# A change to a kernel

A Trainium2 kernel in Tile. Each change is traced through the code before it is run; then its result is given, and at the end why.

## The inputs

From the reference program:

~~~python
D_MODEL = 1024
BATCH = 1
SEQ = 512
DEPTH = 2
CHUNK = 64
N_MIXERS = 2
HEAD_SIZE = 64
N_HEADS = D_MODEL // HEAD_SIZE
D_FF = 4 * D_MODEL
CONV_WIDTH = 3
D_DECAY_LORA = 64
D_AAA_LORA = 64
D_MV_LORA = 32
D_GATE_LORA = 160
N_CONV_LAYERS = (DEPTH + 1) // 2
N_RWKV_LAYERS = DEPTH // 2
N_VRES = max(N_RWKV_LAYERS - 1, 0)
N_MOD = 6
NORM_EPS = 1e-6
GN_EPS = 64e-5
N_A_LAYERS = DEPTH // 2
N_B_LAYERS = DEPTH - N_A_LAYERS
GDN_HEADS = 8
GDN_DK = 128
GDN_DV = 128
GDN_KDIM = GDN_HEADS * GDN_DK
GDN_VDIM = GDN_HEADS * GDN_DV
QKV_DIM = 2 * GDN_KDIM + GDN_VDIM
GDN_PROJ_DIM = QKV_DIM + GDN_VDIM + 2 * GDN_HEADS
CONV_WIDTH_2 = 4
SB_HEADS = 8
SB_DH = D_MODEL // SB_HEADS
SB_DIM = SB_HEADS * SB_DH
Q_BLOCK = 128
D_FF_2 = -(-8 * D_MODEL // (3 * 256)) * 256
EPS = 1e-6
_drawn_inputs = setup_inputs
def setup_inputs(seed=0):
    out = dict(first_inputs(seed))
    for name, value in second_inputs(seed + 1).items():
        if name != "x":
            out[name + "_2"] = value
    return out
def setup_inputs(seed=0):
    import zlib
    import numpy as np
    out = dict(_drawn_inputs(seed))
    spreads = {}
    factors = {'rw_w1': 8.0,
     'rw_w2': 8.0,
     'rw_a0': 7.363,
     'rw_a1': 7.137,
     'rw_a2': 7.176,
     'rw_k_k': 2.97,
     'rw_ln_w': 7.011,
     'rw_ln_b': 8.0,
     'attn_norm_2': 5.245,
     'ffn_norm_2': 5.213,
     'gdn_o_gain_2': 8.0,
     'kv_norm_2': 24.507,
     'k_gain_2': 24.186,
     'sb_q_gain_2': 23.656}
    for name, (base, spread) in spreads.items():
        noise = np.random.default_rng([zlib.crc32(name.encode()), seed]).standard_normal(out[name].shape)
        drawn = base * np.exp(spread * noise) if base else spread * noise
        out[name] = __import__('jax').numpy.asarray(drawn.astype(out[name].dtype))
    for name, factor in factors.items():
        out[name] = (out[name] * factor).astype(out[name].dtype)
    return out
~~~

## The kernel

This version passes the check below. Parts that the changes do not touch are left out, as marked.

~~~python
from contextlib import ExitStack
import numpy as np
import concourse.bass as bass
import concourse.tile as tile
from concourse import mybir
from concourse._compat import with_exitstack
F32 = mybir.dt.float32
F32R = mybir.dt.float32r
AF = mybir.ActivationFunctionType
ALU = mybir.AluOpType
P = 128
S = 512
D = 1024
KD = 8
# ... lines 15 to 33 left out
VEC = {n: i * KD for i, n in enumerate(_vec_names())}
NVEC = len(VEC) * KD
VEC_OG = NVEC
VEC_KG = NVEC + 1
VEC_QG = NVEC + 2
NVEC += 3
CST = {}
_c = 0
# ... lines 42 to 48 stand in the diff
NCST = _c
def _consts():
    c = np.zeros((P, NCST), np.float32)
    i = np.arange(P)
    def put(n, a):
        o, w = CST[n]
        c[:, o:o + w] = a
    blk = (i[:, None] // 64) == (i[None, :] // 64)
    put("ident", np.eye(P))
    put("bd1", blk)
    put("hsel", blk[:, ::64])
    put("bdc", np.eye(P) - blk / 64.0)
    put("bdm", blk / 64.0)
    put("strict_bd", blk & (i[:, None] < i[None, :]))
    put("incl_st", (i[:, None] % 64) <= i[None, :64])
    put("addm", np.where(i[None, :] >= i[:, None], 0.0, NEG))
# ... lines 65 to 74 stand in the diff
    kt = k // P
    return np.ascontiguousarray(w.reshape(kt, P, m // bc, bc).transpose(2, 1, 0, 3)).reshape(m // bc, P, kt * bc)
def _cols(*ws, width=P):
    n = ws[0].shape[1] // width
    return np.concatenate([w[:, j * width:(j + 1) * width] for j in range(n) for w in ws], axis=1)
def _feat(v):
    return np.asarray(v).reshape(KD, P).T
def layout(I):
    I = {k: np.asarray(v) for k, v in I.items()}
    A = {}
    A["x"] = np.ascontiguousarray(I["x"][0].T.reshape(KD, P, S).transpose(1, 0, 2))
    vec = np.zeros((P, NVEC), np.float32)
    def put(n, v):
        vec[:, VEC[n]:VEC[n] + KD] = _feat(v)
# ... lines 89 to 126 left out
        sl = slice(m * P, (m + 1) * P)
# ... lines 128 to 154 left out
NRAW = 4
NSPL = 2
PSB = {"mm": 2, "pA": 2, "pB": 2, "pC": 1, "pO": 1}
class Ctx:
    pass
class Kern:
    def __init__(self, ctx, tc, A, out):
        self.ctx, self.tc, self.nc, self.A, self.out = ctx, tc, tc.nc, A, out
        self.const = ctx.enter_context(tc.tile_pool(name="const", bufs=1))
        self.wp = ctx.enter_context(tc.tile_pool(name="wp", bufs=3))
        self.pp = ctx.enter_context(tc.tile_pool(name="pp", bufs=1, space=bass.MemoryType.PSUM))
# ... lines 166 to 179 left out
    def C(self, n):
        if n in self.fill:
            return self.fill[n][:, :]
        o, w = CST[n]
        return self.cst[:, o:o + w]
    def V(self, n, k=None):
        o = VEC[n]
        return self.vec[:, o:o + KD] if k is None else self.vec[:, o + k:o + k + 1]
    def phase(self, name):
        st = ExitStack()
        self.tmp = st.enter_context(self.tc.tile_pool(name="t" + name, bufs=2))
        return st
    def t(self, pool, tag, shape=(P, S), dt=F32, bufs=None):
        if tag in ("c0", "c1", "c2"):
            bufs = 1
        return pool.tile(list(shape), dt, tag=tag, name=tag, bufs=bufs)
    def ps(self, tag):
        return self.pp.tile([P, S], F32, tag=tag, name=tag, bufs=PSB[tag])
    def psa(self, tag="pA"):
        return self.ps("pA")
    def psm(self):
        return self.ps("mm")
    def wstream(self, src, kt=KD):
        nc = self.nc
        for ap in src:
            raw = self.t(self.wp, "raw", (P, KD, P), F32, NRAW)
            rv = raw[:, :kt, :]
            nc.sync.dma_start(rv, ap.rearrange("p (k c) -> p k c", k=kt))
            yield self.wsplit(rv, kt)
    def wsplit(self, rv, kt=KD, n=P):
        hi = self.t(self.wp, "whi", (P, KD, P), F32R, NSPL)[:, :kt, :n]
        lo = self.t(self.wp, "wlo", (P, KD, P), F32R, NSPL)[:, :kt, :n]
        self.split(rv, hi, lo)
        return hi, lo
    def mm(self, w, ahi, alo, ps=None, kt=KD, start=True, stop=True, msz=P):
        nc = self.nc
        hi, lo = w
# ... lines 217 to 227 left out
        ps = [self.psm(), self.psm()]
# ... lines 229 to 234 left out
    def tiles(self, ws, n, ahi, alo):
        for p in self.mm2(ws, ahi, alo):
            yield p
        for _ in range(n - 2):
            yield self.mm(next(ws), ahi, alo)
    def pmul(self, out, a, b, op=ALU.mult):
        self.nc.gpsimd.tensor_tensor(out, a, b, op)
# ... lines 242 to 245 left out
        hi = [self.t(pool, f"{tag}h{k}", (P, S), F32R, bufs) for k in range(n)]
        lo = [self.t(pool, f"{tag}l{k}", (P, S), F32R, bufs) for k in range(n)]
# ... lines 248 to 252 left out
        self.last_act = nc.scalar.activation(e, c, AF.Silu)
# ... lines 254 to 258 left out
        for kk in range(2):
# ... lines 260 to 268 left out
        ps = self.psa("adaps")
# ... lines 270 to 274 left out
        for _ in range(n):
# ... lines 276 to 286 left out
    def rstd(self, ps, eps, out=None, scale=-0.5, tag="t1"):
        nc = self.nc
        l = self.t(self.tmp, tag)
        nc.scalar.activation(l, ps, AF.Ln, bias=self.C(eps))
        r = out if out is not None else self.t(self.tmp, "t2" if tag == "t1" else "c2")
        nc.scalar.activation(r, l, AF.Exp, scale=scale)
        return r
# ... lines 294 to 296 left out
        nc.scalar.activation(t, r, AF.Square, scale=float(np.sqrt(0.5)))
        nc.vector.scalar_tensor_tensor(t, ps, eps, t, ALU.add, ALU.mult)
        nc.vector.scalar_tensor_tensor(r, t, 1.5, r, ALU.subtract, ALU.mult, reverse0=True)
        return r
    def norm_rstd(self, out=None):
        ps = self.psa("normps")
# ... lines 303 to 307 left out
        sh, sc = self.mod[i][3 * j], self.mod[i][3 * j + 1]
        G = self.t(self.tmp, "G", (P, KD))
        nc.vector.scalar_tensor_tensor(G, sc, 1.0, self.V(f"norm_g{i}{j}"), ALU.add, ALU.mult)
        hi, lo = (None, None) if keep is not None else self.acts(pool, tag)
# ... lines 312 to 321 left out
        hi, lo = self.acts(pool, tag)
# ... lines 323 to 326 left out
    def add_x(self, ps, m, gate=None, last=None):
# ... lines 328 to 335 left out
        nc, A = self.nc, self.A
# ... lines 337 to 370 left out
        ws = self.tiles(self.wstream([self.A[name][b] for b in range(8)]), 8, yh, yl)
# ... lines 372 to 374 left out
    def out_proj2(self, name, pool, tag, Y, gate=None):
        src = self.A[name]
# ... lines 377 to 383 left out
        raw = self.t(self.wp, "raw", (P, KD, P), F32, NRAW)
        self.nc.sync.dma_start(raw, src[:, :, n * P:].rearrange("b p c -> p b c"))
        hi, lo = self.wsplit(raw)
# ... lines 387 to 391 left out
        nc, A = self.nc, self.A
# ... lines 393 to 419 left out
            down(3, prev)
    def table(self, after=None, name="natural_log_exp_and_others"):
        if after is None:
            self.nc.scalar.preload_act_table_set(name)
# ... lines 424 to 499 stand in the diff
                self.rwkv_proj(pool, scr, mr, nrm)
            yk = outer.enter_context(tc.tile_pool(name="ry", bufs=1))
            Y = [self.t(yk, f"y{k}") for k in range(KD)]
            with self.phase("rb"), tc.tile_pool(name="rb", bufs=1) as pool:
                self.table(self.last_act)
                omk = self.t(pool, "omk", (P, KD))
                nc.vector.tensor_scalar(omk, self.V("k_a"), -1.0, 1.0, ALU.mult, ALU.add)
                one65 = self.t(pool, "one65", (P, 8, 65))
# ... lines 508 to 522 stand in the diff
    def rwkv_proj(self, pool, scr, mr, nrm):
        nc, A = self.nc, self.A
        tt, stt, ts = nc.vector.tensor_tensor, nc.vector.scalar_tensor_tensor, nc.vector.tensor_scalar
        act = nc.scalar.activation
        def T(tag, shape=(P, S), bufs=1):
            return self.t(pool, tag, shape, F32, bufs)
        rr = self.norm_rstd()
        sh, scl = self.mod[1][0], self.mod[1][1]
        G = self.t(self.tmp, "G", (P, KD))
# ... lines 532 to 549 left out
        def lora(j, c0, ns, ps, start=True, stop=True):
# ... lines 551 to 570 left out
        def kout(m, ps):
# ... lines 572 to 574 left out
            sq = self.t(self.tmp, "t0")
            act(sq, t, AF.Square, scale=self.V("k_k", m))
            pk = self.psa()
            for c in range(4):
                nc.tensor.matmul(pk[:, 2 * c:2 * c + 2], sq[:, c * P:(c + 1) * P], self.C("hsel"), start=True, stop=True)
            ts(nrm[:, m, :], pk[:, 0:8], 1e-24, None, ALU.max)
        def w2(m, c0):
            raw = self.t(self.wp, "raw", (P, KD, P), F32, NRAW).rearrange("p k c -> p (k c)")[:, :256]
            nc.sync.dma_start(raw, A["l2"][m][:, c0:c0 + 256])
# ... lines 584 to 589 stand in the diff
                ps = self.psa("lo2")
# ... lines 591 to 597 stand in the diff
            ps = self.psa("lo2")
            for q, (a, b) in enumerate(((wh, Tg[0]), (wh, Tg[1]), (wl, Tg[0]))):
                nc.tensor.matmul(ps, a[:, 0:P], b, start=q == 0, stop=False)
            nc.vector.tensor_copy(wh[64:96, P:], wl[64:96, P:].bitcast(F32))
            nc.tensor.matmul(ps, wh[0:96, P:], Tg2[0:96, :], start=False, stop=True)
            t = self.t(self.tmp, "t2")
# ... lines 604 to 606 left out
        ws = self.tiles(self.wstream(wk), 8, *mr)
        for m in range(2):
            kout(m, next(ws))
        pw = self.ps("pB")
        lora(1, 0, (P,), (pw,), stop=False)
        kout(2, next(ws))
        lora(4, P, (P,), (pw,), start=False)
        kout(3, next(ws))
        Tw, Ta = small(AF.Tanh, pw[0:64, :]), small(AF.Copy, pw[64:P, :])
        pg, pg2 = self.ps("pB"), self.ps("pC")
# ... lines 617 to 625 left out
        nc.scalar.copy(Tg2[0:32, :], t[0:32, :])
        nc.scalar.copy(Tg2[64:96, :], t[0:32, :])
        tt(Tg2[32:64, :], t[0:32, :], Tg2[0:32, :].bitcast(F32), ALU.subtract)
        mix(3, mv)
        for m in range(5, 8):
            lora2(2 * m - 10)
            lora2(2 * m - 9)
# ... lines 633 to 639 stand in the diff
        for m in range(KD):
            t = self.t(self.tmp, "t2")
# ... lines 642 to 791 stand in the diff
                                                                   space=bass.MemoryType.DRAM) as dp:
            rb = self.t(pool, "rfin")
            self.norm_rstd(rb)
            fa = self.t(pool, "fa", (P, KD))
            nc.vector.tensor_tensor(fa, self.V("final_g"), self.V("attn_norm0"), ALU.mult)
            ah, al = self.gained(pool, lambda k: fa[:, k:k + 1], "a")
# ... lines 798 to 800 left out
            r12 = self.t(pool, "r12")
# ... lines 802 to 813 left out
                nc.tensor.matmul(pt[:, c * 16:(c + 1) * 16], ab[:, c * P:(c + 1) * P], self.C("ident")[:16, :16],
                                 start=True, stop=True)
# ... lines 816 to 827 left out
            pt = self.psa("gt")
# ... lines 829 to 831 left out
            ngc = self.t(pool, "ngc", (P, 4, 8))
            gc = pt[:, 0:32].rearrange("p (c h) -> p c h", c=4)
            nc.scalar.activation(ngc, gc, AF.Copy, scale=-1.0)
            kdc = self.t(pool, "kdc", (P, 4, 8))
            nc.vector.tensor_tensor(kdc, pt[:, 32:64].rearrange("p (c h) -> p c h", c=4), ngc, ALU.add)
            nc.scalar.activation(kdc, kdc, AF.Exp)
            pr = self.psa("gr")
            for c in range(4):
                nc.tensor.matmul(pr[0:8, c * P:(c + 1) * P], g[:, c, :], self.C("tri_incl"), start=True, stop=True)
            gcr = self.t(pool, "gcr", (8, S))
            nc.scalar.copy(gcr, pr[0:8, :])
            ber = self.t(pool, "ber", (8, S))
            self.sigmoid(ber, ab[0:8, :])
            rows = dp.tile([2, 8, S], F32, name="rows")
            nc.sync.dma_start(rows[0], gcr)
# ... lines 847 to 859 stand in the diff
        e = self.t(pool, tag, shape)
        nc.scalar.activation(e, z, AF.Abs)
        nc.scalar.activation(e, e, AF.Exp, scale=-1.0)
        nc.scalar.activation(e, e, AF.Ln, bias=self.C("one"))
        nc.vector.scalar_tensor_tensor(out, z, 0.0, e, ALU.max, ALU.add)
        return e
    def sigmoid(self, e, c, eng=None):
        nc = self.nc
        n = e.shape[0]
        (eng or nc.gpsimd).tensor_scalar(e, c, -40.0, None, ALU.max)
        nc.scalar.activation(e, e, AF.Exp, scale=-1.0)
        nc.scalar.activation(e, e, AF.Ln, bias=self.C("one")[:n])
        nc.scalar.activation(e, e, AF.Exp, scale=-1.0)
    def silu(self, pool, c):
# ... lines 874 to 880 stand in the diff
            return self.t(pool, tag, shape, F32, bufs)
        def v3(a):
            return a.rearrange("p (c t) -> p c t", c=4)
        gcb, beb = T("gcb"), T("beb")
        nc.sync.dma_start(gcb, rows[0, hd:hd + 1, :].to_broadcast([P, S]))
        nc.sync.dma_start(beb, rows[1, hd:hd + 1, :].to_broadcast([P, S]))
# ... lines 887 to 890 left out
        for c in range(4):
            nc.scalar.activation(Dm[:, c * P:(c + 1) * P], gcb[:, c * P:(c + 1) * P], AF.Exp,
                                 bias=ngc[:, c, hd:hd + 1])
        s = {}
        for t in "qkv":
# ... lines 896 to 904 left out
            if t != "v":
# ... lines 906 to 909 left out
                rr = self.rstd(pn, "eps6")
                stt(c, c, 128.0 ** -0.5 if t == "q" else 1.0, rr, ALU.mult, ALU.mult)
        ps = self.mm(next(ws), ah, al)
# ... lines 913 to 918 left out
        LT, At = T("LT"), T("At", bufs=2)
        pk, pq = self.psa("pk"), self.psa("pq")
        for c in range(4):
            sl = slice(c * P, (c + 1) * P)
            nc.tensor.matmul(pk[:, sl], k[:, sl], kb[:, sl], start=True, stop=True)
            nc.tensor.matmul(pq[:, sl], k[:, sl], q[:, sl], start=True, stop=True)
        tt(At, pq, Dm, ALU.mult)
        tt(v3(Dm), v3(Dm), self.C("strict")[:, None, :].to_broadcast([P, 4, P]), ALU.mult)
        stt(LT, pk, -1.0, Dm, ALU.mult, ALU.mult)
        pk, pv = self.psa("pkt"), self.psa("pvt")
# ... lines 929 to 936 stand in the diff
            nc.scalar.activation(bv[:, sl], pv[:, sl], AF.Copy, scale=beta[:, c, hd:hd + 1])
# ... lines 938 to 944 stand in the diff
            sl = slice(c * P, (c + 1) * P)
            pp = self.ps("pC")
            pr, pu, pS = pp[:, 0:P], pp[:, P:2 * P], pp[:, 2 * P:3 * P]
            if c > 0:
                nc.tensor.matmul(pr, ke[:, sl], Sst, start=True, stop=True)
                rhs = T("rhs", (P, P), 2)
                tt(rhs, bv[:, sl], pr, ALU.subtract)
# ... lines 952 to 954 left out
            U = T("U", (P, P), 2)
            nc.scalar.copy(U, pu)
            if c < 3:
                nc.tensor.matmul(pS, kd[:, sl], U, start=True, stop=True)
                Sn = T("S", (P, P), 2)
# ... lines 960 to 970 left out
        sq = self.t(self.tmp, "c1")
        nc.scalar.activation(sq, o, AF.Square)
        pn = self.ps("pC")
        nc.tensor.matmul(pn, self.C("ones128"), sq, start=True, stop=True)
        rr = self.rstd(pn, "eps6", tag="c1")
        tt(o, o, rr, ALU.mult)
        stt(o, o, self.vec[:, VEC_OG:VEC_OG + 1], z, ALU.mult, ALU.mult)
    def ffn(self, i, last=False):
        nc, A = self.nc, self.A
# ... lines 980 to 1019 left out
        nc, A, tc = self.nc, self.A, self.tc
# ... lines 1021 to 1035 left out
    def sb_head(self, pool, h, ws, ka, qa, rb, qg, O):
        nc = self.nc
        tt, stt = nc.vector.tensor_tensor, nc.vector.scalar_tensor_tensor
        def T(tag, shape=(P, S), bufs=1):
            return self.t(pool, tag, shape, F32, bufs)
        def normed(ps, tag, gain):
            a = T(tag, bufs=2)
            tt(a, ps, rb, ALU.mult)
            sq = self.t(self.tmp, "t0")
            nc.scalar.activation(sq, a, AF.Square)
            pn = self.psa("pn")
            nc.tensor.matmul(pn, self.C("ones128"), sq, start=True, stop=True)
            rr = self.refine(self.rstd(pn, "eps6"), pn, 1e-6)
            stt(a, a, gain, rr, ALU.mult, ALU.mult)
            return a
        R = self.t
        k = normed(self.mm(next(ws), *ka), "sk", self.vec[:, VEC_KG:VEC_KG + 1])
        ps = self.mm(next(ws), *ka)
        v = T("sv")
        tt(v, ps, rb, ALU.mult)
        q = normed(self.mm(next(ws), *qa), "sq", qg)
# ... lines 1057 to 1063 stand in the diff
        acc = None
        att = [None] * 4
        ones, suf = self.sbc
        for i in range(3, -1, -1):
            n = S - i * P
            sl = slice(i * P, S)
            pz = self.ps("pB")
# ... lines 1071 to 1078 left out
            pc = self.ps("pC")
# ... lines 1080 to 1104 left out
        on = (lambda n: phases is None or n in phases)
# ... lines 1106 to 1108 left out
        order = [(i, j, b) for i in range(2) for j in jord for b in range(4)]
# ... lines 1110 to 1162 left out
~~~

## The check

Each version is built for the chip and then run in the instruction-level simulator with its race detector on. The run must end, and the outputs must be finite and agree with the reference within bounds. A version can fail by a data race, a semaphore race, a deadlock, NaN or inf, wrong values, a read of memory that it has not written, or a refusal by the build. The simulator fills memory that was never written with NaN and refuses most reads of bytes that still belong to an earlier tile. Tile gives a tile its slot at its first write; tiles of one tag take their slots in the order in which the code first writes them, while other ready work may be reordered; a deadlock over slots is found when the kernel is built.

## Change 1, to the kernel above

~~~diff
--- before.py
+++ after.py
@@ -42,7 +42,7 @@
 for _n, _w in (
     ("ident", 128), ("bd1", 128), ("hsel", 2), ("bdc", 128), ("bdm", 128),
     ("strict_bd", 128), ("incl_st", 64), ("addm", 128), ("strict", 128), ("tri_incl", 128), ("suffix", 128),
-    ("lv16", 128), ("lv32", 128), ("lv64", 128),
+    ("lv2", 128), ("lv4", 128), ("lv8", 128), ("lv16", 128), ("lv32", 128), ("id64", 64), ("lc1", 64),
     ):
     CST[_n] = (_c, _w)
     _c += _w
@@ -65,10 +65,14 @@
     put("strict", i[:, None] < i[None, :])
     put("tri_incl", i[:, None] <= i[None, :])
     put("suffix", i[:, None] > i[None, :])
-    for b in (16, 32, 64):
+    for b in (1, 2, 4, 8, 16, 32):
         same = (i[:, None] // (2 * b)) == (i[None, :] // (2 * b))
         m = same & ((i[:, None] // b) % 2 == 1) & ((i[None, :] // b) % 2 == 0)
-        put(f"lv{b}", m)
+        if b > 1:
+            put(f"lv{b}", m)
+        else:
+            put("lc1", m.T[:, :64] + m.T[:, 64:])
+    put("id64", np.eye(P)[:, :64] + np.eye(P)[:, 64:])
     return c
 def _blocks(w, bc=P):
     k, m = w.shape
@@ -424,76 +428,60 @@
         else:
             with self.tc.issue_after(after.ins):
                 self.nc.scalar.preload_act_table_set(name)
-    def inv_scratch(self, dp, n, bufs=2):
-        nc = self.nc
-        sc = []
-        z = self.t(self.wp, "raw", (P, KD, P), F32, NRAW).rearrange("p k c -> p (k c)")[:, :129]
-        nc.gpsimd.memset(z, 0.0)
-        for i in range(bufs):
-            d1 = dp.tile([n * 129 * P], F32, name=f"ivd{i}")
-            d2 = dp.tile([n * 129 * P], F32, name=f"ive{i}")
-            nc.sync.dma_start(d2[:].rearrange("(n p c) -> p n c", n=n, p=P), z[:, None, :].to_broadcast([P, n, 129]))
-            sc.append((d1, d2))
-        return sc
-    def tri_inv(self, pool, sc, LT, n, top):
+    def inv_steps(self, pool, L1, LT, LB, n, XF, top, bufs=2):
         nc = self.nc
         tt = nc.vector.tensor_tensor
-        d1, d2 = sc
-        def diag(d):
-            return d[:].rearrange("(u z) -> u z", z=2064)[:, 0:2048].rearrange("u (r k) -> u r k", k=P)[:, :, 0:16]
-        def full(d):
-            return d[:].rearrange("(c z) -> c z", z=129 * P)[:, 0:P * P].rearrange("c (p k) -> p c k", k=P)
-        nm = 8 * n
-        nc.sync.dma_start(full(d1), LT)
-        M = self.t(pool, "ivM", (nm, 16, 16))
-        nc.sync.dma_start(M, diag(d1))
-        X16 = self.t(pool, "ivX16", (nm, 16, 16))
-        T16 = self.t(pool, "ivT16", (nm, 16, 16))
-        nc.gpsimd.memset(X16, 0.0)
-        nc.gpsimd.memset(X16.rearrange("p i j -> p (i j)")[:, 0:256:17], 1.0)
-        for j in range(15):
-            k = 15 - j
-            self.pmul(T16[:, :k, :j + 1], M[:, j, j + 1:][:, :, None].to_broadcast([nm, k, j + 1]),
-                      X16[:, j, :j + 1][:, None, :].to_broadcast([nm, k, j + 1]))
-            self.pmul(X16[:, j + 1:, :j + 1], X16[:, j + 1:, :j + 1], T16[:, :k, :j + 1], ALU.add)
-        nc.sync.dma_start(diag(d2), X16)
-        X = self.t(pool, "ivX", (P, n, P), bufs=2 if top == 32 else 1)
-        nc.sync.dma_start(X, full(d2))
-        XT = self.t(pool, "ivXT", (P, n, P), bufs=2)
-        def flip():
-            nc.vector.transpose(XT.rearrange("p n c -> p (n c)"), X.rearrange("p n c -> p (n c)"))
-        flip()
-        b = 16
-        while b <= top:
-            msk = self.C(f"lv{b}")[:, None, :].to_broadcast([P, 4, P])
-            for h in range(0, n, 4):
-                def prod(lhsT, rhs, o):
-                    ps = self.ps("pB").rearrange("p (n c) -> p n c", n=4)
-                    for q in range(4):
-                        nc.tensor.matmul(ps[:, q], lhsT[:, h * (lhsT is not T) + q], rhs[:, o + q], start=True, stop=True)
-                    return ps
-                T = None
-                pt = prod(LT, X, h)
-                T = self.t(pool, "ivT", (P, 4, P))
-                tt(T, pt, msk, ALU.mult)
-                if b > 16:
-                    p2 = prod(T, XT, h)
-                if b < top:
-                    p1 = prod(XT, T, 0)
-                    tt(X[:, h:h + 4], p1, X[:, h:h + 4], ALU.add)
-                if b > 16:
-                    tt(XT[:, h:h + 4], p2, XT[:, h:h + 4], ALU.add)
-            if b == 16:
-                flip()
+        X = self.t(pool, "ivX", (P, n, 64), bufs=bufs)
+        XT = self.t(pool, "ivXT", (P, n, 64), bufs=bufs)
+        def flip(o, i):
+            nc.vector.transpose(o.rearrange("p n c -> p (n c)"), i.rearrange("p n c -> p (n c)"))
+        def halves(ps):
+            v = ps.rearrange("p (e n c) -> p e n c", e=2, n=n)
+            return v[:, 0], v[:, 1]
+        self.pmul(XT, L1, self.C("id64")[:, None, :].to_broadcast([P, n, 64]), ALU.add)
+        flip(X, XT)
+        yield
+        yield
+        b = 2
+        while b <= 32:
+            pt, p2 = halves(self.ps("pB"))
+            msk = self.C(f"lv{b}").rearrange("p (h c) -> p h c", h=2)[:, None, :, :].to_broadcast([P, n, 2, 64])
+            T = self.t(pool, "ivT", (P, n, 2, 64))
+            for q in range(n):
+                nc.tensor.matmul(pt[:, q], LB[:, q], X[:, q], start=True, stop=True)
+            yield
+            tt(T, pt[:, :, None, :].to_broadcast([P, n, 2, 64]), msk, ALU.mult)
+            yield
+            for q in range(n):
+                nc.tensor.matmul(p2[:, q], T[:, q].rearrange("p h c -> p (h c)"), XT[:, q], start=True, stop=True)
+            yield
+            if b == 32 and top == 64:
+                p1, pe = halves(self.ps("pB"))
+                for q in range(n):
+                    nc.tensor.matmul(p1[0:64, q], XT[0:64, q], T[0:64, q, 0, :], start=True, stop=True)
+                tt(X[0:64], X[0:64], p1[0:64], ALU.add)
+            if b < 32:
+                tt(XT, XT, p2, ALU.add)
+                flip(X, XT)
+            else:
+                for h in range(2):
+                    pr = slice(64 * h, 64 * h + 64)
+                    tt(XF[pr, :, pr], XT[pr], p2[pr], ALU.add)
+            yield
             b *= 2
-        return XT
+        if top == 64:
+            for q in range(n):
+                nc.tensor.matmul(p1[64:P, q], LT[0:64, q, 64:P], X[0:64, q], start=True, stop=True)
+            nc.scalar.copy(X[64:P], p1[64:P])
+            for q in range(n):
+                nc.tensor.matmul(pe[0:64, q], X[64:P, q], XF[64:P, q, 64:P], start=True, stop=True)
+            nc.scalar.copy(XF[0:64, :, 64:P], pe[0:64])
     def rwkv(self):
         nc, A, tc = self.nc, self.A, self.tc
         with ExitStack() as outer:
             dp = outer.enter_context(tc.tile_pool(name="rd", bufs=1, space=bass.MemoryType.DRAM))
             scr = {n: [dp.tile([P, S], F32, name=f"s{n}{m}") for m in range(KD)] for n in "kvwag"}
             keep = outer.enter_context(tc.tile_pool(name="rk", bufs=1))
-            sc = self.inv_scratch(dp, 4)
             nrm = self.t(keep, "nrm", (P, KD, 8))
             mr = self.acts(keep, "mr")
             with self.phase("ra"), tc.tile_pool(name="ra", bufs=1) as pool:
@@ -508,15 +496,13 @@
                 nc.gpsimd.memset(one65, 1.0)
                 nc.gpsimd.memset(one65[:, :, 0:1], 0.0)
                 bds, q = {}, 0
-                for n in ("A", "B", "K", "V", "NB", "NK"):
-                    bds[n] = [self.t(pool, f"bd{n}{i}", (P, 4, 2, 64)) for i in range(1 if n in "BK" else 2)]
+                for n in ("A", "B", "K", "V", "NB", "NK", "X", "S", "U"):
+                    bds[n] = [self.t(pool, f"bd{n}{i}", (P, 1 if n in "SU" else 4, 2, 64))
+                              for i in range(1 if n in "BK" else 2)]
                     for z in bds[n]:
                         (nc.vector if q % 2 else nc.gpsimd).memset(z, 0.0)
                         q += 1
-                ws = self.tiles(self.wstream([A["rkv"][b] for b in range(8)]), 8, *mr)
-                self.nunit = 0
-                for m in range(KD):
-                    self.wkv_pair(pool, m, next(ws), scr, sc, bds, nrm, omk, one65, Y)
+                self.wkv(pool, self.wstream([A["rkv"][b] for b in range(8)]), mr, scr, bds, nrm, omk, one65, Y)
                 self.sqtag = "c0"
                 self.out_proj2("rwo", keep, "mr", Y, self.mod[1][2])
                 self.sqtag = "t0"
@@ -584,6 +570,7 @@
             hl = [self.t(pool, f"l2{x}", (P, 256), F32R, 2) for x in "hl"]
             self.split(raw, *hl)
             return hl
+        sig = []
         def lora2(m):
             wh, wl = w2(m, 0)
             for nm, T2, c0 in (("w", Tw, 0), ("a", Ta, P)):
@@ -591,7 +578,7 @@
                 nc.tensor.matmul(ps, wh[:, c0:c0 + P], T2, start=True, stop=False)
                 nc.tensor.matmul(ps, wl[0:64, c0:c0 + P], T2[0:64, :], start=False, stop=True)
                 t = self.t(self.tmp, "t1")
-                self.last_act = act(t, ps, AF.Sigmoid, bias=self.V(nm + "0", m))
+                sig.append(act(t, ps, AF.Sigmoid, bias=self.V(nm + "0", m)))
                 nc.sync.dma_start(scr[nm][m], t)
         def gate2(m):
             wh, wl = w2(m, 256)
@@ -633,7 +620,10 @@
             kout(m, next(ws))
         lora2(6)
         lora2(7)
-        self.last_act = act(nrm[:, :, :], nrm[:, :, :], AF.Sqrt)
+        with ExitStack() as es:
+            for i in sig:
+                es.enter_context(self.tc.issue_after(i.ins))
+            self.last_act = act(nrm[:, :, :], nrm[:, :, :], AF.Sqrt)
         nc.vector.reciprocal(nrm[:, :, :], nrm[:, :, :])
         ws = self.tiles(self.wstream(wv), 8, *mv)
         mix(0, mr)
@@ -642,150 +632,275 @@
             nc.scalar.copy(t, next(ws))
             nc.sync.dma_start(scr["v"][m], t)
             gate2(m)
-    def wkv_pair(self, pool, m, rps, scr, sc, bds, nrm, omk, one65, Y):
-        nc = self.nc
-        tt, stt = nc.vector.tensor_tensor, nc.vector.scalar_tensor_tensor
-        act = nc.scalar.activation
+    def wkv(self, pool, ws, mr, scr, bds, nrm, omk, one65, Y):
+        nc = self.nc
+        tt, stt, ts = nc.vector.tensor_tensor, nc.vector.scalar_tensor_tensor, nc.vector.tensor_scalar
+        act, mmul = nc.scalar.activation, nc.tensor.matmul
         DEC = float(np.exp(-0.5))
+        pr, un, wq = {}, {}, [next(ws)]
         def T(tag, shape=(P, S), bufs=1):
             return self.t(pool, tag, shape, F32, bufs)
         def v3(t):
             return t.rearrange("p (c t) -> p c t", c=8)
         def f2(t):
             return t.rearrange("p c t -> p (c t)")
-        k, a, v = T("ldk"), T("lda", bufs=2), T("ldv", bufs=2)
-        lw = T("ldw", (P, 8, 65))
-        nc.gpsimd.memset(lw[:, :, 0:1], 0.0)
-        nc.sync.dma_start(lw[:, :, 1:65], v3(scr["w"][m][:]))
-        for t, n in ((k, "k"), (a, "a"), (v, "v")):
-            nc.sync.dma_start(t, scr[n][m])
-        r = T("rr")
-        nc.scalar.copy(r, rps)
-        cs, cm = T("cs", (P, 8, 65)), T("cm", (P, 8, 65))
-        nc.vector.tensor_tensor_scan(f2(cs), f2(one65), f2(lw), 0.0, ALU.mult, ALU.add)
-        tt(cm, cs, cs[:, :, 32:33].to_broadcast([P, 8, 65]), ALU.subtract)
-        ep, em = cs, lw[:, :, 1:65]
-        act(ep, cm, AF.Exp, scale=-DEC)
-        act(em, cm[:, :, 1:65], AF.Exp, scale=DEC)
-        fc = T("fc", (P, 8), 2)
-        tt(fc[:, 0:7], cm[:, 0:7, 64], cm[:, 1:8, 0], ALU.subtract)
-        act(fc[:, 0:7], fc[:, 0:7], AF.Exp, scale=-DEC)
-        pn = self.psa()
-        nb = T("nb")
-        nv = nrm[:, m, :][:, :, None].to_broadcast([P, 8, 64])
-        nc.scalar.copy(v3(nb), nv)
-        for c in range(4):
-            sl = slice(c * P, (c + 1) * P)
-            nc.tensor.matmul(pn[:, sl], nb[:, sl], self.C("ident"), start=True, stop=True)
-        kk = nb
-        stt(kk, k, self.V("k_k", m), pn, ALU.mult, ALU.mult)
-        k2 = T("k2", bufs=2)
-        act(k2, a, AF.Identity, scale=self.V("k_a", m), bias=omk[:, m:m + 1])
-        tt(k2, k2, k, ALU.mult)
-        ar = T("ar", (P, 8, 2, 64), 2)
-        stt(ar[:, :, 0, :], v3(kk), -1.0, ep[:, :, 0:64], ALU.mult, ALU.mult)
-        tt(ar[:, :, 1, :], v3(r), ep[:, :, 1:65], ALU.mult)
-        bo = r
-        stt(bo, r, self.V("r_k", m), k2, ALU.mult, ALU.mult)
-        pb = self.psa("pb")
-        nc.tensor.matmul(pb, self.C("bd1"), bo, start=True, stop=True)
-        bov = T("bov", bufs=2)
-        tt(bov, pb, v, ALU.mult)
-        tt(a, kk, a, ALU.mult)
-        tt(v3(a), v3(a), em, ALU.mult)
-        tt(v3(k2), v3(k2), em, ALU.mult)
-        yps = self.ps("pO")
-        st = None
-        for u in range(2):
-            st = self.wkv_half(pool, u, a, k2, v, ar, fc, sc, bds, yps, st)
-        g = T("ldg")
-        nc.sync.dma_start(g, scr["g"][m])
-        y = self.t(self.tmp, "c0")
-        nc.scalar.copy(y, yps)
-        pc = self.ps("pC")
-        nc.tensor.matmul(pc, self.C("bdc"), y, start=True, stop=True)
-        sq = self.t(self.tmp, "c1")
-        act(sq, pc, AF.Square)
-        yc = self.t(self.tmp, "c0")
-        nc.scalar.copy(yc, pc)
-        pv = self.ps("pC")
-        nc.tensor.matmul(pv, self.C("bdm"), sq, start=True, stop=True)
-        rr = self.rstd(pv, "epsg", tag="c1")
-        tt(yc, yc, rr, ALU.mult)
-        act(yc, yc, AF.Identity, bias=self.V("ln_b", m), scale=self.V("ln_w", m))
-        self.pmul(yc, yc, bov, ALU.add)
-        self.pmul(Y[m], g, yc)
-    def wkv_half(self, pool, u, a, k2, v, ar, fc, sc, bds, yps, Sb):
-        nc = self.nc
-        tt, stt, ts = nc.vector.tensor_tensor, nc.vector.scalar_tensor_tensor, nc.vector.tensor_scalar
-        def T(tag, shape=(P, S), bufs=1):
-            return self.t(pool, tag, shape, F32, bufs)
-        def v3(t):
-            return t.rearrange("p (c t) -> p c t", c=8)
-        un = self.nunit
-        self.nunit += 1
-        bd = {n: b[un % len(b)] for n, b in bds.items()}
-        c4 = slice(4 * u, 4 * u + 4)
-        def diag(n, src):
+        def diag(u, n, src):
+            z = bds[n][u % len(bds[n])]
             for h in range(2):
-                pr = slice(64 * h, 64 * h + 64)
-                (nc.scalar.copy if h else nc.vector.tensor_copy)(bd[n][pr, :, h, :], src[pr])
-        LT, MakT = T("LT", (P, 4, P), 2), T("MakT", (P, 4, P), 3)
-        MrbT, MrkT = T("MrbT", (P, 4, 64), 3), T("MrkT", (P, 4, 64), 3)
-        sbd4 = self.C("strict_bd").rearrange("p (h t) -> p h t", h=2)[:, None, :, :].to_broadcast([P, 4, 2, 64])
-        inc4 = self.C("incl_st")[:, None, :].to_broadcast([P, 4, 64])
-        for n, src, dA, dR in (("B", a, LT, MrbT), ("K", k2, MakT, MrkT)):
-            diag(n, v3(src)[:, c4, :])
-            pg = self.psa("pg")
+                p = slice(64 * h, 64 * h + 64)
+                (nc.scalar.copy if h else nc.vector.tensor_copy)(z[p, :, h, :], src[p])
+            return z.rearrange("p c h t -> p c (h t)")
+        def proj(m):
+            hi, lo = wq.pop()
+            ps = pr[m, "r"] = self.psm()
+            for k in range(KD):
+                if k == 4 and m < KD - 1:
+                    wq.append(next(ws))
+                for j, (a, b) in enumerate(((hi, mr[0]), (hi, mr[1]), (lo, mr[0]))):
+                    mmul(ps, a[:, k, :], b[k], start=k == 0 and j == 0, stop=k == KD - 1 and j == 2)
+                    yield
+        def factors(m):
+            k, a, v = T("ldk"), T("lda", bufs=2), T("ldv", bufs=2)
+            lw = T("ldw", (P, 8, 65))
+            nc.gpsimd.memset(lw[:, :, 0:1], 0.0)
+            nc.sync.dma_start(lw[:, :, 1:65], v3(scr["w"][m][:]))
+            for t, n in ((k, "k"), (a, "a"), (v, "v")):
+                nc.sync.dma_start(t, scr[n][m])
+            yield
+            yield
+            nb = T("nb")
+            nc.scalar.copy(v3(nb), nrm[:, m, :][:, :, None].to_broadcast([P, 8, 64]))
+            cs = T("cs", (P, 8, 65))
+            nc.vector.tensor_tensor_scan(f2(cs), f2(one65), f2(lw), 0.0, ALU.mult, ALU.add)
+            mid = T("mid", (P, 8))
+            nc.vector.tensor_copy(mid, cs[:, :, 32])
+            yield
+            pn = self.psa()
             for c in range(4):
-                nc.tensor.matmul(pg[:, c * P:(c + 1) * P], bd[n][:, c].rearrange("p h t -> p (h t)"),
-                                 ar[:, 4 * u + c].rearrange("p a t -> p (a t)"), start=True, stop=True)
-            p4 = pg.rearrange("p (c a t) -> p c a t", c=4, a=2)
-            tt(dA.rearrange("p c (h t) -> p c h t", h=2), p4[:, :, 0:1, :].to_broadcast([P, 4, 2, 64]), sbd4, ALU.mult)
-            tt(dR, p4[:, :, 1, :], inc4, ALU.mult)
-        XT = self.tri_inv(pool, sc[un % 2], LT, 4, 32)
-        diag("A", ar[:, c4, 0, :])
-        for src, n in ((a, "NB"), (k2, "NK"), (v, "V")):
-            pt = self.psa("pt")
-            for c in range(2):
-                nc.tensor.matmul(pt[:, c * P:(c + 1) * P], src[:, (2 * u + c) * P:(2 * u + c + 1) * P],
-                                 self.C("ident"), start=True, stop=True)
-            p4 = pt[:, 0:256].rearrange("p (c h f) -> p c h f", c=2, h=2)
-            for e in range(2):
+                nc.tensor.transpose(pn[:, c * P:(c + 1) * P], nb[:, c * P:(c + 1) * P], self.C("ident"))
+            yield
+            self.pmul(cs, cs, mid[:, :, None].to_broadcast([P, 8, 65]), ALU.subtract)
+            kk = nb
+            stt(kk, k, self.V("k_k", m), pn, ALU.mult, ALU.mult)
+            k2 = T("k2", bufs=2)
+            act(k2, a, AF.Identity, scale=self.V("k_a", m), bias=omk[:, m:m + 1])
+            yield
+            yield
+            self.pmul(k2, k2, k)
+            fc = T("fc", (P, 8), 2)
+            tt(fc[:, 0:7], cs[:, 0:7, 64], cs[:, 1:8, 0], ALU.subtract)
+            ep = lw
+            act(ep, cs, AF.Exp, scale=-DEC)
+            yield
+            yield
+            em = cs[:, :, 1:65]
+            act(fc[:, 0:7], fc[:, 0:7], AF.Exp, scale=-DEC)
+            act(em, em, AF.Exp, scale=DEC)
+            self.pmul(a, kk, a)
+            ar = T("ar", (P, 8, 2, 64), 2)
+            stt(ar[:, :, 0, :], v3(kk), -1.0, ep[:, :, 0:64], ALU.mult, ALU.mult)
+            yield
+            yield
+            self.pmul(v3(a), v3(a), em)
+            r = T("rr")
+            nc.scalar.copy(r, pr.pop((m, "r")))
+            yield
+            yield
+            tt(ar[:, :, 1, :], v3(r), ep[:, :, 1:65], ALU.mult)
+            yield
+            yield
+            stt(r, r, self.V("r_k", m), k2, ALU.mult, ALU.mult)
+            yield
+            pb = self.psa("pb")
+            mmul(pb, self.C("bd1"), r, start=True, stop=True)
+            yield
+            self.pmul(v3(k2), v3(k2), em)
+            bov = T("bov", bufs=2)
+            tt(bov, pb, v, ALU.mult)
+            pr[m] = a, k2, v, ar, fc, bov
+            yield
+            yield
+            for u in (2 * m, 2 * m + 1):
+                yield from gram(u, a, k2, ar)
+        def gram(u, a, k2, ar):
+            c4 = slice(4 * (u % 2), 4 * (u % 2) + 4)
+            sbd4 = self.C("strict_bd").rearrange("p (h t) -> p h t", h=2)[:, None, :, :].to_broadcast([P, 4, 2, 64])
+            inc4 = self.C("incl_st")[:, None, :].to_broadcast([P, 4, 64])
+            LT, MakT = T("LT", (P, 4, P), 2), T("MakT", (P, 4, P), 3)
+            MrbT, MrkT = T("MrbT", (P, 4, 64), 3), T("MrkT", (P, 4, 64), 3)
+            L1 = T("L1", (P, 4, 64))
+            for n, src, dA, dR in (("B", a, LT, MrbT), ("K", k2, MakT, MrkT)):
+                z = diag(u, n, v3(src)[:, c4, :])
+                yield
+                pg = self.psa("pg")
+                for c in range(4):
+                    mmul(pg[:, c * P:(c + 1) * P], z[:, c], ar[:, c4][:, c].rearrange("p a t -> p (a t)"),
+                         start=True, stop=True)
+                yield
+                p4 = pg.rearrange("p (c a t) -> p c a t", c=4, a=2)
+                if n == "B":
+                    tt(L1, p4[:, :, 0, :], self.C("lc1")[:, None, :].to_broadcast([P, 4, 64]), ALU.mult)
+                tt(dA.rearrange("p c (h t) -> p c h t", h=2), p4[:, :, 0:1, :].to_broadcast([P, 4, 2, 64]), sbd4,
+                   ALU.mult)
+                tt(dR, p4[:, :, 1, :], inc4, ALU.mult)
+                yield
+                yield
+            un[u] = LT, L1, MakT, MrbT, MrkT
+        def inverse(u):
+            LT, L1 = un[u][:2]
+            XF = bds["X"][u % 2].rearrange("p c h t -> p c (h t)")
+            yield from self.inv_steps(pool, L1, LT, LT, 4, XF, 32, 1)
+        def copies(u):
+            a, k2, v, ar = pr[u // 2][:4]
+            un[u, "A"] = diag(u, "A", ar[:, 4 * (u % 2):4 * (u % 2) + 4, 0, :])
+            V = un[u, "V"] = T("V", (P, 4, 64), 2)
+            yield
+            for src, n in ((a, "NB"), (k2, "NK"), (v, "V")):
+                pt = self.psa("pt")
+                z = bds[n][u % 2]
+                for c in range(2):
+                    o, i = pt[:, c * P:(c + 1) * P], src[:, (2 * (u % 2) + c) * P:(2 * (u % 2) + c + 1) * P]
+                    if n == "V":
+                        mmul(o, i, self.C("bdc"), start=True, stop=True)
+                    else:
+                        nc.tensor.transpose(o, i, self.C("ident"))
+                yield
+                p4 = pt[:, 0:256].rearrange("p (c h f) -> p c h f", c=2, h=2)
+                for e in range(2):
+                    for h in range(2):
+                        p, pe = slice(64 * h, 64 * h + 64), p4[64 * e:64 * e + 64, :, h, :]
+                        nc.scalar.copy(z[p, e::2, h, :], pe)
+                        if n == "V":
+                            nc.scalar.copy(V[p, e::2, :], pe)
+                yield
+                yield
+                yield
+        def chain(u):
+            MakT, MrbT, MrkT = un[u][2:]
+            ar, fc = pr[u // 2][3:5]
+            V, A = un[u, "V"], un[u, "A"]
+            XF, VB, NB, NK = (bds[n][u % 2].rearrange("p c h t -> p c (h t)") for n in ("X", "V", "NB", "NK"))
+            if u % 2 == 0:
+                pr["y"] = self.ps("pO")
+                pr["S"] = None
+            yps = pr["y"]
+            late = []
+            for c in range(4):
+                cg = 4 * (u % 2) + c
+                pp = self.ps("pC")
+                pr1, pu, pS = pp[:, 0:64], pp[:, 64:P], pp[:, P:P + 64]
+                if cg > 0:
+                    S0, S0b = pr["S"]
+                    mmul(pr1, A[:, c], S0, start=True, stop=False)
+                mmul(pr1, MakT[:, c], V[:, c], start=cg == 0, stop=True)
+                yield
+                rhs = T("rhs", (P, 64), 2)
+                nc.scalar.copy(rhs, pr1)
+                yield
+                mmul(pu, XF[:, c], rhs, start=True, stop=True)
+                yield
+                U, Ub = T("U", (P, 64), 2), bds["U"][cg % 2][:, 0]
+                nc.vector.tensor_copy(U, pu)
                 for h in range(2):
-                    nc.scalar.copy(bd[n][64 * h:64 * h + 64, e::2, h, :], p4[64 * e:64 * e + 64, :, h, :])
-        bdm = {n: bd[n].rearrange("p c h t -> p c (h t)") for n in ("A", "V", "NB", "NK")}
-        for c in range(4):
-            cg = 4 * u + c
-            pp = self.ps("pC")
-            pr1, pu, pS = pp[:, 0:P], pp[:, P:2 * P], pp[:, 2 * P:3 * P]
-            if cg > 0:
-                nc.tensor.matmul(pr1, bdm["A"][:, c], Sb, start=True, stop=False)
-            nc.tensor.matmul(pr1, MakT[:, c], bdm["V"][:, c], start=cg == 0, stop=True)
-            rhs = T("rhs", (P, P), 2)
-            nc.scalar.copy(rhs, pr1)
-            nc.tensor.matmul(pu, XT[:, c], rhs, start=True, stop=True)
-            U = T("U", (P, P), 2)
-            nc.vector.tensor_copy(U, pu)
-            if cg < 7:
-                nc.tensor.matmul(pS, bdm["NK"][:, c], bdm["V"][:, c], start=True, stop=False)
-                nc.tensor.matmul(pS, bdm["NB"][:, c], U, start=False, stop=True)
+                    nc.scalar.copy(Ub[64 * h:64 * h + 64, h], pu[64 * h:64 * h + 64])
                 f = fc[:, cg:cg + 1]
-                Sn = T("S", (P, P), 2)
+                if 0 < cg < 7:
+                    Sf = T("Sf", (P, 64))
+                    act(Sf, S0, AF.Copy, scale=f)
+                yield
+                if cg < 7:
+                    mmul(pS, NK[:, c], V[:, c], start=True, stop=False)
+                    mmul(pS, NB[:, c], U, start=False, stop=True)
+                def out(c=c, cg=cg, Ub=Ub, S0b=S0b if cg else None):
+                    yo = yps[:, cg * 64:(cg + 1) * 64]
+                    mmul(yo, VB[:, c], MrkT[:, c], start=True, stop=False)
+                    if cg > 0:
+                        mmul(yo, S0b, ar[:, cg, 1, :], start=False, stop=False)
+                    mmul(yo, Ub.rearrange("p h t -> p (h t)"), MrbT[:, c], start=False, stop=True)
+                late.append(out)
                 if cg > 0:
-                    Sf = T("Sf", (P, P), 2)
-                    nc.scalar.activation(Sf, Sb, AF.Copy, scale=f)
-                    stt(Sn, pS, f, Sf, ALU.mult, ALU.add)
-                else:
-                    ts(Sn, pS, f, None, ALU.mult)
-            yo = yps[:, cg * 64:(cg + 1) * 64]
-            nc.tensor.matmul(yo, bdm["V"][:, c], MrkT[:, c], start=True, stop=False)
-            if cg > 0:
-                nc.tensor.matmul(yo, Sb, ar[:, cg, 1, :], start=False, stop=False)
-            nc.tensor.matmul(yo, U, MrbT[:, c], start=False, stop=True)
-            if cg < 7:
-                Sb = Sn
-        return Sb
+                    while late:
+                        late.pop(0)()
+                yield
+                if cg < 7:
+                    Sn = T("S", (P, 64), 2)
+                    if cg > 0:
+                        stt(Sn, pS, f, Sf, ALU.mult, ALU.add)
+                    else:
+                        ts(Sn, pS, f, None, ALU.mult)
+                    Snb = bds["S"][cg % 2][:, 0]
+                    for h in range(2):
+                        nc.scalar.copy(Snb[64 * h:64 * h + 64, h], Sn[64 * h:64 * h + 64])
+                    pr["S"] = Sn, Snb.rearrange("p h t -> p (h t)")
+                yield
+        def norm(m):
+            yps, bov = pr["y"], pr[m][5]
+            g = T("ldg")
+            nc.sync.dma_start(g, scr["g"][m])
+            sq = self.t(self.tmp, "c1")
+            act(sq, yps, AF.Square)
+            yield
+            yield
+            yield
+            pv = self.psm()
+            mmul(pv, self.C("bdm"), sq, start=True, stop=True)
+            yield
+            rr = self.rstd(pv, "epsg", tag="c1")
+            yield
+            yield
+            yc = self.t(self.tmp, "c0")
+            tt(yc, yps, rr, ALU.mult)
+            act(yc, yc, AF.Identity, bias=self.V("ln_b", m), scale=self.V("ln_w", m))
+            yield
+            yield
+            self.pmul(yc, yc, bov, ALU.add)
+            yield
+            yield
+            self.pmul(Y[m], g, yc)
+        tc = self.tc
+        seen = len(nc.cur_bb.bb.instructions)
+        last = {}
+        engines = (nc.tensor.engine, nc.vector.engine, nc.scalar.engine, nc.gpsimd.engine)
+        nosync = mybir.DependencyInfo(mybir.DependencyClass.NoSync, mybir.DependencyReason.DATA)
+        def step(g):
+            if g is None:
+                return None
+            return g if next(g, self) is not self else None
+        NU = 2 * KD
+        W = 12
+        G = C = K = I = R = N = None
+        projs = [proj(m) for m in range(KD)]
+        for s in range(-2 * W - 5 - 24, NU * W + 8):
+            u, o = s // W, s % W
+            if o == 0:
+                C = chain(u) if 0 <= u < NU else None
+                K = copies(u + 1) if 0 <= u + 1 < NU else None
+                I = inverse(u + 1) if 0 <= u + 1 < NU else None
+                if u % 2 == 0 and u >= 2:
+                    N = norm(u // 2 - 1)
+            if (s + 29) % 24 == 0 and 0 <= (s + 29) // 24 < KD:
+                G = factors((s + 29) // 24)
+            I = step(I)
+            C = step(C)
+            N = step(N)
+            G = step(G)
+            K = step(K)
+            I = step(I)
+            C = step(C)
+            K = step(K)
+            N = step(N)
+            G = step(G)
+            if (s + 49) % 24 == 0 and 0 <= (s + 49) // 24 < KD:
+                R = projs[(s + 49) // 24]
+            R = step(R)
+            ins = nc.cur_bb.bb.instructions
+            for i in ins[seen:]:
+                if i.engine in engines:
+                    p = last.get(i.engine)
+                    if p is not None:
+                        tc.add_manual_dep(i, p, nosync, reason="slot order")
+                    last[i.engine] = i.name
+            seen = len(ins)
     def gdn(self):
         nc, A, tc = self.nc, self.A, self.tc
         with self.phase("gd"), tc.tile_pool(name="gd", bufs=1) as pool, tc.tile_pool(name="gdd", bufs=1,
@@ -847,13 +962,15 @@
             nc.sync.dma_start(rows[1], ber)
             O = [self.t(pool, f"o{k}") for k in range(KD)]
             ws = self.wstream([A["gin"][b] for b in range(32)])
-            sc = self.inv_scratch(dp, 4)
+            xf = [self.t(pool, f"xf{i}", (P, 4, P)) for i in range(2)]
+            for z in xf:
+                nc.gpsimd.memset(z, 0.0)
             pads = {t: [self.t(pool, f"pad{t}{i}", (P, S + 3)) for i in range(1)] for t in "qkv"}
             for t in "qkv":
                 for pdt in pads[t]:
                     nc.gpsimd.memset(pdt[:, 0:3], 0.0)
             for hd_ in range(8):
-                self.gdn_head(pool, hd_, ws, ah, al, r12, pads, rows, sc[hd_ % 2], beta, ngc, kdc, O)
+                self.gdn_head(pool, hd_, ws, ah, al, r12, pads, rows, xf[hd_ % 2], beta, ngc, kdc, O)
             self.out_proj2("gout", pool, "a", O)
     def softplus(self, out, z, pool, tag, shape, zlin=None):
         nc = self.nc
@@ -874,7 +991,7 @@
         e = self.t(self.tmp, "t2")
         self.sigmoid(e, c)
         self.nc.vector.tensor_tensor(c, c, e, ALU.mult)
-    def gdn_head(self, pool, hd, ws, ah, al, r12, pads, rows, sc, beta, ngc, kdc, O):
+    def gdn_head(self, pool, hd, ws, ah, al, r12, pads, rows, XT, beta, ngc, kdc, O):
         nc = self.nc
         tt, stt, ts = nc.vector.tensor_tensor, nc.vector.scalar_tensor_tensor, nc.vector.tensor_scalar
         def T(tag, shape=(P, S), bufs=1):
@@ -929,8 +1046,8 @@
         kd, bv = T("kd", bufs=2), T("bv", bufs=2)
         for c in range(4):
             sl = slice(c * P, (c + 1) * P)
-            nc.tensor.matmul(pk[:, sl], k[:, sl], self.C("ident"), start=True, stop=True)
-            nc.tensor.matmul(pv[:, sl], v[:, sl], self.C("ident"), start=True, stop=True)
+            nc.tensor.transpose(pk[:, sl], k[:, sl], self.C("ident"))
+            nc.tensor.transpose(pv[:, sl], v[:, sl], self.C("ident"))
         for c in range(4):
             sl = slice(c * P, (c + 1) * P)
             nc.scalar.activation(kd[:, sl], pk[:, sl], AF.Copy, scale=kdc[:, c, hd:hd + 1])
@@ -938,7 +1055,14 @@
         tt(q, q, egb, ALU.mult)
         ke = T("ke", bufs=2)
         tt(ke, kb, egb, ALU.mult)
-        XT = self.tri_inv(pool, sc, v3(LT), 4, 64)
+        LB = T("LB", (P, 4, P))
+        self.pmul(LB, v3(LT), self.C("bd1")[:, None, :].to_broadcast([P, 4, P]))
+        L1 = T("L1", (P, 4, 64))
+        for h in range(2):
+            pr = slice(64 * h, 64 * h + 64)
+            tt(L1[pr], v3(LT)[pr, :, pr], self.C("lc1")[pr, None, :].to_broadcast([64, 4, 64]), ALU.mult)
+        for _ in self.inv_steps(pool, L1, v3(LT), LB, 4, XT, 64):
+            pass
         po = self.ps("pO")
         Sst = None
         for c in range(4):
@@ -1057,7 +1181,7 @@
         pv = self.psa("pv")
         for c in range(4):
             sl = slice(c * P, (c + 1) * P)
-            nc.tensor.matmul(pv[:, sl], v[:, sl], self.C("ident"), start=True, stop=True)
+            nc.tensor.transpose(pv[:, sl], v[:, sl], self.C("ident"))
         vn = T("vn", bufs=2)
         nc.scalar.copy(vn, pv)
         po = self.ps("pO")
~~~

### Trace

1. The hunks in order.
   - Constants: `lv64` goes; `lv2`, `lv4`, `lv8`, `id64` and `lc1` come.
   - `inv_scratch` and `tri_inv` (DRAM round trip) become the generator `inv_steps`, with tags `ivX`, `ivXT`, `ivT`, PSUM tag `pB`, and output `XF`.
   - `rwkv`: zeroed `bds` gain X, S and U; the loop over `wkv_pair` becomes one call of `wkv`.
   - `rwkv_proj`: the sigmoids are collected in `sig`, and Sqrt is queued behind each.
   - `wkv`: generators `proj`, `factors`/`gram`, `inverse`, `copies`, `chain`, `norm`, interleaved by a step loop. Tags include `L1` (1 buffer), `LT` (2), `MakT`, `MrbT`, `MrkT` (3), and PSUM `pC`, `pO`, `mm`, `pA`. `add_manual_dep` chains each compute engine's instructions.
   - `gdn`: `xf` tiles replace the scratch; `LB` and `L1` are new. Three identity matmuls become `transpose`.

2. Constants. The loop `for b in (1, 2, 4, 8, 16, 32)` puts `lv2` to `lv32`, and `lc1` for b = 1. Each name is in the width table: 128 for the masks, 64 for `id64` and `lc1`. No removed name is still read in the printed lines. Closed.

3. `inv_steps` in `gdn`. The level-32 output goes to `XF[pr, :, pr]`, whose two diagonal blocks are written for both h. The corner is written by `nc.scalar.copy(XF[0:64, :, 64:P], pe[0:64])`; the remaining corner keeps the memset zero of `xf`. `pt`, `p2` and later `p1`, `pe` each take 256 columns, so a pair fills 512 fp32, one bank. Each product is a complete start/stop group, so a later `start` clears bits but no sum in progress. Nothing fails here.

4. Sqrt order: `for i in sig: es.enter_context(self.tc.issue_after(i.ins))`. All sixteen sigmoids are traced before this point (`lora2` 0 to 7), so every edge points backwards. Closed.

5. Chaining in `wkv`. For every new instruction on tensor, vector, scalar or gpsimd, `tc.add_manual_dep(i, p, nosync, reason="slot order")` orders it behind the previous one of its engine in code order. After this, a vector instruction that cannot get a slot holds back every later vector instruction of the loop. Slot lifetimes must therefore fit the code order exactly.

6. Timetable. `G`, `C` and `I` are each stepped twice per s.
   - `factors(m)` starts at s = 24m−29, so its step j falls at 24m−29+(j−1)//2.
   - `chain(u)` starts at s = 12u, with 6 yields per c and 24 in all.
   - `inverse(u)` starts at s = 12(u−1).
   - Yields of `factors` before `gram`: 2 after the loads, then 3, 4, 5–6, 7–8, 9–10, 11–12, 13–14, 15, 16, 17–18.
   - First `gram`: step 19 (diag B), 20 (`pg`), 21 (writes `L1`, `LT`, `MrbT`), 23, 24, 25 (writes `MakT`, `MrkT`).
   - Second `gram`: step 27 (diag B), 28, 29 (writes `L1`, `LT`, `MrbT`), 31, 32, 33 (`MakT`, `MrkT`).

7. Is `r` projected before it is copied? `proj(m)` issues its 24 matmuls at s = 24m−49 to 24m−26; `r` is copied in step 11, at 24m−24. Yes. Tag `mm` holds two at most: at s = 25 the `norm(0)` tile comes after `proj(2)` was read at s = 24, with `proj(3)` live. Closed, given slots taken from a free pool.

8. `LT`, 2 buffers, m = 1. Unit 3 is first written in step 29, s = −5+14 = 9. Unit 1 is last read by `mmul(pt, LB, X)` in step 19 of `inverse(1)`, s = 0+9 = 9, in the first `I` of that s, which precedes the first `G`. It fits with no margin.

9. `MrbT`, 3 buffers, m = 1. First writes: unit 0 at s = −19, unit 1 at −15, unit 2 at −5+10 = 5, unit 3 at 9. Which are free at s = 9?
   - Unit 0 is read in `mmul(yo, Ub..., MrbT[:, c], ...)`. For c = 3, `out` runs in segment 18+5 = 23 of `chain(0)`, at s = 11.
   - Unit 1 is read by `chain(1)`, which starts at s = 12. Unit 2 is read later still.

   All three slots are held at s = 9, and the fourth write has none.

10. Can unit 0 be released while the vector write waits? Its last reader is a tensor instruction at s = 11. Ahead of it in the tensor chain stands `mmul(pS, NB[:, c], U, ...)` for c = 3, which reads `U`. That `U` is written by `nc.vector.tensor_copy(U, pu)` in segment 22 of `chain(0)`, s = 10. This copy is a vector instruction, chained behind the `MrbT` write of s = 9. The cycle is: `MrbT` unit 3 waits for the slot of unit 0; unit 0 waits for `out(3)`; `out(3)` waits for `U`; `U` waits in the vector chain behind `MrbT` unit 3. No schedule that respects the chain breaks it.

11. `L1`, one buffer, shows the same thing separately. Unit 3 is written at s = 9, while unit 2 is read by `self.pmul(XT, L1, ...)` in `inverse(2)` at s = 12. That gpsimd write needs the single `ivXT` slot, which `inverse(1)` holds until `tt(XF[pr, :, pr], XT[pr], p2[pr], ALU.add)` in its step 22, s = 10. This too is a vector instruction behind the stalled one. In code order the `L1` write even comes a few instructions before the `MrbT` write, so it closes its own cycle first. At m = 0 no earlier `ivXT` exists, so the first pair gets through.

12. `MakT` and `MrkT`: unit 3 is written in step 33, s = 11, first `G`. `out(3)` of `chain(0)` runs in the first `C` of s = 11, before it. These fit.

13. `norm` against `chain` at s = 24. `C = step(C)` runs before `N = step(N)`. The first segment of `chain(2)` executes `pr["y"] = self.ps("pO")`; only then does the body of `norm(0)` run `yps, bov = pr["y"], pr[m][5]`. So `yps` is the new tile, whose first write is the `out` calls of cg = 1, in step 11 of `chain(2)` at s = 29. `act(sq, yps, AF.Square)` therefore reads an unwritten tile, a second fault. It lies at s = 24, behind the stall at s = 9 on every chained engine.

14. `gdn` transposes: `nc.tensor.transpose(pk[:, sl], k[:, sl], self.C("ident"))` has fp32 input and fp32 PSUM output, which the Trainium skill's PSUM page allows (a transpose writes its input dtype). Not a fault.

15. Weighing. The slot cycles of steps 10 and 11 hold on every schedule, arise at the second pair, and need only the printed buffer counts and the chain. They are met while the build assigns slots, before anything can be simulated. The read of the wrong `pO` tile is certain too, but belongs to a later point of the order and, as a read of unwritten memory, would show in simulation. The forecast is a deadlock over slots found at build, with the unwritten read as the next candidate.

Verdict before the run: it deadlocks (chance of passing: 3 in 100).

### Result

The version deadlocked.

~~~text
DeadlockException: Deadlock detected!
Tile ldg_7263 (needed by I-7264, InstDMACopy from kernel.py::839) is waiting for a slot of tag 'ldg' (without tag= or offset=, a tile's tag is its name) of pool 'rb' (bufs=1); all of that tag's slots are held by ldg_6775.
Tile raw_8494 (needed by I-8495, InstDMACopy from kernel.py::211) is waiting for a slot of tag 'raw' (without tag= or offset=, a tile's tag is its name) of pool 'wp' (bufs=4); all of that tag's slots are held by raw_6542, raw_7030, raw_7518, raw_8006.
Tile ldk_7169 (needed by I-7175, InstDMACopy from kernel.py::668) is waiting for a slot of tag 'ldk' (without tag= or offset=, a tile's tag is its name) of pool 'rb' (bufs=1); all of that tag's slots are held by ldk_6681.
Tile lda_7170 (needed by I-7176, InstDMACopy from kernel.py::668) is waiting for a slot of tag 'lda' (without tag= or offset=, a tile's tag is its name) of pool 'rb' (bufs=2); all of that tag's slots are held by lda_6237, lda_6682.
Tile ldv_7171 (needed by I-7177, InstDMACopy from kernel.py::668) is waiting for a slot of tag 'ldv' (without tag= or offset=, a tile's tag is its name) of pool 'rb' (bufs=2); all of that tag's slots are held by ldv_6238, ldv_6683.
Tile ivXT_6550 (needed by I-6551, InstTensorTensor from kernel.py::245) is waiting for a slot of tag 'ivXT' (without tag= or offset=, a tile's tag is its name) of pool 'rb' (bufs=1); all of that tag's slots are held by ivXT_6296.
Tile L1_6479 (needed by I-6503, InstTensorTensor from kernel.py::742) is waiting for a slot of tag 'L1' (without tag= or offset=, a tile's tag is its name) of pool 'rb' (bufs=1); all of that tag's slots are held by L1_6380.
If the tiles on a line above must be live at the same time, raise bufs= for their tag or give some of them another tag.
  line 1282, in kernel: with tile.TileContext(nc) as tc:
~~~

## Trying a fix

Step 11 found it: `L1_6479` (I-6503) waits for `L1_6380`, whose reader waits with `ivXT_6550` (I-6551) for `ivXT_6296`. Steps 10 and 13 found `MrbT` and the wrong `pO` tile. Six idle steps before the odd `gram` cure both slot cycles without more memory; `norm` receives its tile.

~~~diff
--- before.py
+++ after.py
@@ -722,4 +722,5 @@
             yield
             for u in (2 * m, 2 * m + 1):
+                yield from (None,) * (u % 2 * 6)
                 yield from gram(u, a, k2, ar)
         def gram(u, a, k2, ar):
@@ -834,6 +835,6 @@
                     pr["S"] = Sn, Snb.rearrange("p h t -> p (h t)")
                 yield
-        def norm(m):
-            yps, bov = pr["y"], pr[m][5]
+        def norm(m, yps):
+            bov = pr[m][5]
             g = T("ldg")
             nc.sync.dma_start(g, scr["g"][m])
@@ -878,5 +879,5 @@
                 I = inverse(u + 1) if 0 <= u + 1 < NU else None
                 if u % 2 == 0 and u >= 2:
-                    N = norm(u // 2 - 1)
+                    N = norm(u // 2 - 1, pr["y"])
             if (s + 29) % 24 == 0 and 0 <= (s + 29) // 24 < KD:
                 G = factors((s + 29) // 24)
~~~

The odd unit's `L1` and `MrbT` writes move to s = 24m-12, first `G`: after the even unit's `pmul` in the first `I`, and after the old `MrbT` reader at 24m-13. `factors` ends at 24m-9, before its successor at 24m-5. No tile grows. `norm` gets the finished tile before `chain` replaces it. Risks are the tight `bov` slot, the SBUF total and numeric faults hidden so far. Passing is likelier than not. Chance of passing: 77 in 100.

The patched version passed the check.

The run confirms that the three edits together pass the check; on a chip the patched version was not run. The patch cures both slot cycles and the read of the wrong `pO` tile, though no hunk was tested alone. It gives up the early `gram` of the odd unit. `bov` keeps no slack in code order: its write at s = 24m+27 precedes the slot's last read at 24m+28, on gpsimd.

## Why change 1 failed

The rule comes from the loop and the build: a tile gets its slot at its first write, and `add_manual_dep` keeps each compute engine in code order, so the last reader of the slot must not depend on anything behind that write. Before the change, `wkv_pair` handled one pair after another and nothing chained the engines.

The second fault has its own rule: a value held in a shared dictionary must be taken before another generator replaces it.

On a chip. The build stops while the instructions are being ordered, so no program exists and nothing reaches a chip.

The trace in hindsight. The forecast was right. Step 1 lists three new transposes under `gdn`, but by the diff two stand in `gdn_head` and the third in `sb_head`; the forecast does not rest on it. The last sentence of step 5 is too strict: a write may stand before the slot's last read in code order, as long as that read depends on nothing behind the write. The `bov` write is such a case, and the patched version passed with it. Step 11 decided it, and the message bears it out. The `MrbT` cycle of step 10 recounts too, but the message does not name it: that write stands behind the `L1` write in the vector chain, so it was not reached. A second `L1` buffer alone would leave it. The fault of step 13 was not reached either; the patched version lacks it, since `norm` is handed its tile before `chain` replaces `pr["y"]`.

To carry over. When a change interleaves generators and chains each engine in code order, tabulate for every tag the first write of each tile against the last read of the tile whose slot it takes. Follow every engine that read depends on, since one stalled write holds all later instructions of its engine.
